# A change to a kernel

A Trainium2 kernel in raw Bass. Each change is traced through the code before it is run; then its result is given, and at the end why.

## The inputs

From the reference program:

~~~python
D_MODEL = 1024
BATCH = 1
SEQ = 512
DEPTH = 2
N_EVEN = (DEPTH + 1) // 2
N_ODD = DEPTH // 2
GLA_HEADS = 4
GLA_DK = 64
GLA_DV = 128
GLA_GATE_RANK = 16
GLA_GATE_TAU = 16.0
GLA_CHUNK = 64
DSA_HEADS = 4
DSA_HEAD_DIM = 128
IDX_HEADS = 8
IDX_DIM = 64
DSA_TOPK = 256
POOL_WINDOWS = (2, 4, 8, 16)
POOL_GROUPS = 4
POOL_CH = 128
SB_HEADS = 4
SB_HEAD_DIM = 128
BLOCK_Q = 128
ROPE_THETA = 10000.0
NORM_EPS = 1e-6
D_FF = ((8 * D_MODEL + 3 * 256 - 1) // (3 * 256)) * 256
AB_SPLITS = (GLA_HEADS * GLA_DK, GLA_HEADS * GLA_DK, GLA_HEADS * GLA_DV, GLA_GATE_RANK,
             GLA_HEADS * GLA_DV,
             DSA_HEADS * DSA_HEAD_DIM, DSA_HEADS * DSA_HEAD_DIM, DSA_HEADS * DSA_HEAD_DIM,
             IDX_HEADS * IDX_DIM, IDX_DIM, IDX_HEADS)
AB_IN = sum(AB_SPLITS)
D_MIX_AB = GLA_HEADS * GLA_DV + DSA_HEADS * DSA_HEAD_DIM
CD_SPLITS = (POOL_GROUPS * POOL_CH, SB_HEADS * SB_HEAD_DIM, SB_HEADS * SB_HEAD_DIM,
             SB_HEADS * SB_HEAD_DIM)
def setup_inputs(seed=0):
    out = dict(first_inputs(seed))
    for name, value in second_inputs(seed + 1).items():
        if name != "x":
            out[name + "_2"] = value
    for name, value in third_inputs(seed + 2).items():
        if name != "x":
            out[name + "_3"] = value
    return out
def setup_inputs(seed=0):
    import zlib
    import numpy as np
    out = dict(_drawn_inputs(seed))
    spreads = {}
    factors = {'gla_gate_b': 8.0,
     'dsa_q_norm': 3.217,
     'dsa_k_norm': 3.867,
     'ctx_3': 8.0,
     'c_ctx_3': 8.0,
     'b_mod_3': 8.0,
     'g_pre_mix_3': 7.602,
     'g_post_mix_3': 7.729,
     'g_pre_mlp_3': 7.663,
     'g_post_mlp_3': 8.0,
     'ret_decay_logit_3': 8.0,
     'sgu_w_s_3': 3.231,
     'sgu_b_s_3': 8.0,
     'sgu_norm_3': 8.0,
     'w_branch_a_3': 3.412,
     'w_branch_b_3': 3.709}
    for name, (base, spread) in spreads.items():
        noise = np.random.default_rng([zlib.crc32(name.encode()), seed]).standard_normal(out[name].shape)
        drawn = base * np.exp(spread * noise) if base else spread * noise
        out[name] = __import__('jax').numpy.asarray(drawn.astype(out[name].dtype))
    for name, factor in factors.items():
        out[name] = (out[name] * factor).astype(out[name].dtype)
    return out
~~~

## The kernel

This version passes the check below. Parts that the changes do not touch are left out, as marked.

~~~python
from contextlib import ExitStack, contextmanager
import numpy as np
import concourse.bass as bass
from concourse import mybir
F32 = mybir.dt.float32
F32R = mybir.dt.float32r
I32 = mybir.dt.int32
ALU = mybir.AluOpType
ACT = mybir.ActivationFunctionType
AX = mybir.AxisListType
P = 128
S = 512
D = 1024
KD = D // P
# ... lines 15 to 24 left out
RING = 4
SLOT = 8 * P
ADA_RING = 4
POOL = 58
SPLIT_RING = 2
ACT_ROWS = 8
TRIG = (12, 13, 10, 11)
FIRST_ROWS = (0, 2, 4, 6, 8, 14, 16, 18, 20, 22, 24, 26, 28, 34, 36, 38)
# ... lines 33 to 83 left out
def late_constants():
# ... lines 85 to 89 left out
    cols = np.tile(np.arange(64, dtype=np.float32), S // 64)
# ... lines 91 to 105 left out
VECTORS = [
    ("mix_norm", 2 * D), ("ffn_norm", 2 * D), ("ada_b", 2 * 6 * D), ("gla_gate_b", 256), ("gla_out_norm", P),
    ("dsa_q_norm", P), ("dsa_k_norm", P), ("pool_scale", 4 * P), ("sb_q_norm", P), ("sb_k_norm", P),
    ("norm_mix_2", 2 * D), ("norm_ffn_2", 2 * D), ("norm_final_2", D), ("m_conv_w_2", 4 * D), ("m_conv_b_2", D),
    ("m_head_norm_2", D), ("c_b_in_2", 2 * D), ("c_dw_w_2", CONV * D), ("c_dw_b_2", D), ("c_ln_g_2", D),
    ("c_ln_b_2", D), ("c_b_out_2", D), ("f_conv_w_2", 2 * 3 * 2 * FF), ("f_conv_b_2", 2 * 2 * FF),
    ("b_mod_3", 6 * D), ("g_pre_mix_3", D), ("g_post_mix_3", D), ("g_pre_mlp_3", D), ("g_post_mlp_3", D),
# ... lines 113 to 118 left out
STAGES = [
    ("iq", "feat", 4, 8), ("ik", "feat", 1, 8), ("dv", "tok", 4, 8), ("gv", "tok", 4, 8), ("gq", "feat", 2, 8),
# ... lines 121 to 132 left out
STAGE = {s[0]: s for s in STAGES}
# ... lines 134 to 148 left out
def projection_keys():
    keys = []
    for name, kind, tiles, _ in STAGES:
        keys += [(name, t) for t in range(tiles)]
        if name == "ik":
            keys += [("iw", t) for t in range(NB)] + [("glow", 0)]
        if name == "mqk":
# ... lines 156 to 162 stand in the diff
    for t in range(1, 10):
        k += [("stat_d", t - 1)] if t <= 8 else []
        k += [("rot_d", t - 2)] if t >= 2 else []
    k += [("kdt", t) for t in range(2)] + [("att", h) for h in range(4)]
# ... lines 167 to 172 left out
    k += [("ss", 1), ("bc", 1), ("ss", 2), ("bc", 2)]
    k += [("stat_s", t) for t in range(8)] + [("z", 0, j) for j in range(NB)]
    for slot in range(SB_SLOTS):
# ... lines 176 to 180 left out
    k += [("ss", 3), ("bc", 3), ("ss", 4), ("bc", 4)]
    k += [("acol", 0)]
    for slot in range(10):
# ... lines 184 to 190 left out
    k += [("ss", 5), ("bc", 5), ("ss", 6), ("bc", 6), ("ssc", 0), *(("dw", t) for t in range(KD)), ("lnm", 0), ("lnv", 0), ("ss", 7), ("bc", 7)]
    k += [("ss", 8), ("ss", 9), ("bc", 9), ("bc", 8)]
# ... lines 193 to 200 left out
    k += [("ht", half, b) for half in range(2) for b in range(4)]
# ... lines 202 to 230 left out
        self.banks, self.full_sem, self.empty_sem = banks, full, empty
# ... lines 232 to 238 left out
    def filled(self, key):
        return self.full_sem, self.number[key] + 1
    def emptied(self, key):
        n = self.number[key]
        return self.empty_sem[n % RING], n // RING + 1
class Chip:
    def __init__(self, nc, ctx, dram):
        self.dram = dram
        def sb(name, shape, dt=F32):
            return ctx.enter_context(nc.sbuf_tensor(name, shape, dt))
        def sem(name):
            return ctx.enter_context(nc.semaphore(name))
# ... lines 251 to 254 left out
        with ExitStack() as rows:
            self.ada = rows.enter_context(nc.sbuf_tensor("ada_ring", [P, (ADA_RING - 1) * D], F32))
            self.cond = rows.enter_context(nc.sbuf_tensor("cond", [P, 2 * D], F32))
        self.late_r = sb("late_rounded", [P, (ADA_RING + 1) * D], F32R)
        self.sq_const = sb("squares", [P, len(SQUARES) * P])
        self.other = sb("others", [P, sum(v.shape[1] for v in other_constants().values())])
        self.vec = sb("vectors", [P, NV])
# ... lines 262 to 265 left out
        self.mod = sb("mod", [P, 4 * 48])
        self.gain = sb("gain", [P, 9 * 8])
        self.acc = sb("ada_acc", [P, 8])
        self.small = sb("small", [P, 208])
# ... lines 270 to 278 left out
        with ExitStack() as mlstm:
            mlstm.enter_context(nc.sbuf_tensor("below_m_lo", [P, (KD + 36) * S], F32))
# ... lines 281 to 287 left out
        self.sgu_w = self.cond[:, 3 * S:4 * S]
        self.sgu_b = self.cond[:, 2 * S:3 * S]
        banks = [ctx.enter_context(nc.psum_tensor(n, [P, RING, S], F32)) for n in ("proj_banks", "mix_banks")]
        self.proj = Ring(banks[0], sem("proj_full"), [sem(f"proj_empty{i}") for i in range(RING)], projection_keys())
        self.mix = Ring(banks[1], sem("mix_full"), [sem(f"mix_empty{i}") for i in range(RING)], mixing_keys())
        self.landed = [sem(f"w_landed{i}") for i in range(RING)]
        self.first_rows = [sem(f"first_row{i}") for i in range(len(FIRST_ROWS))]
        self.ada_landed = [sem(f"ada_landed{i}") for i in range(ADA_RING)]
# ... lines 296 to 302 stand in the diff
            "p_head", "hm_ready", "hsq_ready", "den_abs", "u_ready", "u_centred", "u_sq", "u_normed", "u_act",
            "x_ready", "r_normed", "ctx_sq", "ctx_scaled", "hc_ready", "final_sq", "final_summed", "final_sum", "vs_var", "vs_std", "vs_ready", "lg_abs", "lg_ready", "table_arg", "table_ready",
            "pr_ready", "sgu_ready", "branch_hi", "branch_lo", "merged", "relu_ready", "mlp_raw", "mlp_hi", "mlp_mid", "grow_diag", "y_sq", "y_root", "x_new", "h10_root", "h10_diag", "h10_hi", "h10_raw", "h10_lo", "out_ready", "out_stored",
        )}
        self.first_chunk, n = {}, 0
        self.first_split, m = {}, 0
        for s in STAGES:
            self.first_chunk[s[0]] = n
# ... lines 311 to 314 left out
    def T(self, i, n=1):
        return self.pool[:, i * S:(i + n) * S]
    def X(self, k):
        return self.x[:, k * S:(k + 1) * S]
    def H(self, k):
        return self.h[:, k * S:(k + 1) * S]
    def ada_slot(self, row):
        q = row % ADA_RING
        if q < ADA_RING - 1:
            return self.ada[:, q * D:(q + 1) * D]
        return self.cond[:, D:2 * D] if row < 80 else self.T(56, 2)
    def ada_has_landed(self, row):
        return self.ada_landed[row % ADA_RING], 16 * (row // ADA_RING + 1)
    def last_mid(self, n, raw=None, rows=None):
        raw, rows = raw or self.relu_raw, rows or self.ada
# ... lines 330 to 334 left out
    def late_tile(self, i):
        src = self.ada if i < 4 else self.cond
        return src[:, (i % 4) * S:(i % 4 + 1) * S]
# ... lines 338 to 359 left out
    def ctx(self, k):
        return self.ada[:, k * CTX:(k + 1) * CTX]
    def q_scale(self, h):
        return self.small[:, 192 + NB * h:192 + NB * (h + 1)]
# ... lines 364 to 405 left out
    def x_scale(self, t):
        return self.small[:, 196 + t:197 + t]
    def y_bias(self, t, n=1):
        return self.small[:, 200 + t:200 + t + n]
    def x_bias(self, t):
        return self.small[:, 204 + t:205 + t]
# ... lines 412 to 424 left out
    def const(self, name):
        at = 0
        for k, v in other_constants().items():
            if k == name:
                return self.other[:, at:at + v.shape[1]]
            at += v.shape[1]
        raise KeyError(name)
    def v(self, name, k=0, n=1):
        return self.vec[:, VCOL[name] + k:VCOL[name] + k + n]
    def m(self, layer, part, k=0, n=1):
        at = 48 * layer + 8 * part + k
        return self.mod[:, at:at + n]
    def g(self, use, k=0, n=1):
        return self.gain[:, 8 * use + k:8 * use + k + n]
    def slot(self, chunk):
        i = chunk % RING
        return self.w[:, i * SLOT:(i + 1) * SLOT]
# ... lines 442 to 449 left out
    def link(self, ins):
        self.done(ins, self.chain)
    def done(self, ins, sem):
        ins.then_inc(sem, 1)
        self.eng.wait_ge(sem, self.next(sem))
# ... lines 455 to 459 left out
MODULATED = {0: (0, 0, 0, 1), 1: (1, 0, 3, 2), 2: (2, 1, 0, 3), 3: (3, 1, 3, 4), 9: (4, 2, 0, 6), 10: (5, 2, 3, 7)}
NORM_OF = {stage: r for r, stage in NORM_AFTER.items()}
PLAIN = {4: ("norm_mix_2", 0), 5: ("norm_ffn_2", 0), 6: ("norm_mix_2", 8), 7: ("norm_ffn_2", 8)}
PLAIN_SPLIT = (4, 5, 7)
SQ0, RSTD = 44, 54
def stat_count(norm):
    return norm if norm < 9 else norm - 1
def h_count(norm, k):
# ... lines 468 to 478 stand in the diff
    for stage in STAGES:
        name, kind, tiles, kt = stage
        first, total = c.first_chunk[name], chunks_of(stage)
        if kt == FT:
            split = c.first_split[name]
            with sp.Fori(0, 2) as i:
                for q in range(12):
                    sp.wait_ge(s["w_split"], i * 12 + (split + q - RING + 1))
                    w = pieces(kt)[q % 3] * P
                    src = d["w_" + name][bass.ds(i * 4 + q // 3, 1)].rearrange("o p f -> p (o f)")[:, (q % 3) * SLOT:(q % 3) * SLOT + w]
                    sp.dma_start(c.slot(first + q)[:, 0:w], src).then_inc(c.landed[(first + q) % RING], 16)
            continue
        looped = kind in ("loop", "branch")
# ... lines 492 to 499 stand in the diff
            use0 = proj.number[(name, 0)]
            with sp.Fori(1, total // RING) as i:
                for q in range(RING):
                    if name in SPLIT:
                        sp.wait_ge(s["w_split"], RING * (i - 1) + (c.first_split[name] + q + 1))
                    else:
                        sp.wait_ge(proj.full_sem, use0 + (RING // per) * (i - 1) + q // per + 1)
                    sp.dma_start(c.slot(first + q), d["w_" + name][bass.ds(i * RING + q, 1)].rearrange("o p f -> p (o f)")) \
                        .then_inc(c.landed[(first + q) % RING], 16)
    for t in range(NB):
        for p in range(2):
            sp.wait_ge(s["out_ready"], 2 * t + p + 1)
            sp.dma_start(d["out"][t * P:(t + 1) * P, p * S:(p + 1) * S], c.late_tile(4 * p + t)).then_inc(s["out_stored"], 16)
    sp.wait_ge(s["out_stored"], 16 * KD)
def chunk_use(c, chunk):
    name = [s[0] for s in STAGES if c.first_chunk[s[0]] <= chunk][-1]
    if name in SPLIT:
        return c.sem["w_split"], c.first_split[name] + chunk - c.first_chunk[name] + 1
    _, kind, tiles, kt = STAGE[name]
    n = chunk - c.first_chunk[name]
# ... lines 520 to 525 left out
def gpsimd_program(nc, pool, c):
    d, s = c.dram, c.sem
    row = lambda ap: ap.partition_broadcast(P)
    pool.dma_start(c.cond[:, 0:D], row(d["c"])).then_inc(s["c_loaded"], 16)
    for dst, src in (
        (c.T(31).bitcast(I32), row(d["positions"])),
        (c.wsmall[:, :], d["w_small"]), (c.gate_up[:, :], d["gla_gate_up"]), (c.m_bias[:, :], d["m_bias"]),
    ):
        pool.dma_start(dst, src).then_inc(s["setup"], 16)
    def modulation(first, count):
        dram = first + len(FIRST_ROWS)
        for q in range(ADA_RING):
            if first > 0:
                pool.wait_ge(s["ada_used"], first + q - ADA_RING + 1)
            pool.dma_start(c.ada_slot(first + q), d["ada"][dram + q]).then_inc(c.ada_landed[q], 16)
        with pool.Fori(1, count // ADA_RING) as i:
            for q in range(ADA_RING):
# ... lines 543 to 550 stand in the diff
    ):
        pool.dma_start(dst, src).then_inc(s["late"], 16)
    pool.wait_ge(s["gla_ready"], 2)
    modulation(32, 48)
    pool.wait_ge(*c.proj.filled(("up0", 2 * FT - 1)))
    pool.dma_start(c.pool_w, d["pool_w"]).then_inc(s["pool_loaded"], 16)
    pool.wait_ge(s["ada_used"], 80)
    pool.dma_start(c.cond[:, 0:D], row(d["c_3"])).then_inc(s["cond_loaded"], 16)
    pool.dma_start(c.cond[:, D:2 * D], row(d["c_ctx_3"])).then_inc(s["cond_loaded"], 16)
    modulation(80, 48)
    pool.wait_ge(s["m_lo_ready"], KD)
    pool.dma_start(c.ada[:, 0:KD * CTX].rearrange("p (k t) -> p k t", k=KD), d["ctx"].rearrange("(k p) t -> p k t", p=P)).then_inc(s["ctx_loaded"], 16)
    pool.wait_ge(*c.proj.filled(("dn2", 7)))
    for t in range(KD):
        for n, k in enumerate(range(CONV - PE_TAPS[t], CONV)):
# ... lines 566 to 569 left out
    pool.wait_ge(*c.mix.filled(("ss", 9)))
# ... lines 571 to 581 left out
def tensor_program(nc, pe, c):
    s, proj, mix, T, H, X = c.sem, c.proj, c.mix, c.T, c.H, c.X
    mm = nc.tensor.matmul
    def open_bank(ring, key):
        pe.wait_ge(*ring.may_fill(key))
        return ring.bank(key)
    def feature_tile(name, t, rhs, n=S, ready=None):
        bank = open_bank(proj, (name, t))
        per = pieces(STAGE[name][3])
        k = 0
        for q, size in enumerate(per):
            chunk = c.first_chunk[name] + t * len(per) + q
            pe.wait_ge(*c.chunk_landed(chunk))
            for i in range(size):
                if ready is not None:
                    pe.wait_ge(*ready(k))
                last = mm(bank[:, 0:n], c.slot(chunk)[:, i * P:(i + 1) * P], rhs(k), start=k == 0, stop=k == sum(per) - 1)
                k += 1
        last.then_inc(proj.full_sem, 1)
    def first_pair(name, r, lo):
        split0 = c.first_split[name]
        keep_clock(open_bank(proj, (name, 0)))
        for k in range(KD):
            pe.wait_ge(s["h_rounded"], 8 * SPLIT_NORMS.index(r) + k + 1)
            w = slice(k * P, (k + 1) * P)
# ... lines 607 to 612 left out
        for t in range(2):
            for k in range(KD):
                pe.wait_ge(s["h_ready"], h_count(r, k))
                last = mm(proj.bank((name, t)), c.hi(split0 + t)[:, k * P:(k + 1) * P], lo(k), start=False, stop=k == KD - 1)
            last.then_inc(proj.full_sem, 1)
    def pair_step(name, k, hi, lo, first=0):
# ... lines 619 to 627 left out
    def split_loop(name, hi, lo, ready, norm=None, started=False):
# ... lines 629 to 631 left out
        def four_tiles(i, first=0):
            for j in range(first, 4):
# ... lines 634 to 636 left out
                for q, size in enumerate(per):
                    n = j * len(per) + q
                    pe.wait_ge(s["w_split"], i * (4 * len(per)) + (split0 + n + 1))
                    for b in range(size):
                        if j == 0 and ready is not None and ready(k) is not None:
                            pe.wait_ge(*ready(k))
# ... lines 643 to 658 left out
        bank, n = open_bank(proj, (name, t)), c.first_split[name] + t
# ... lines 660 to 683 left out
    def token_tiles(name, part, lhs, toks=4, between=None):
        for q in range(4):
            chunk = c.first_chunk[name] + 4 * part + q
# ... lines 687 to 697 left out
    def sum_squares(key, ready, tile, count, n=S, first=0, end=None):
        bank = open_bank(mix, key) if first == 0 else mix.bank(key)
        for k in range(first, end or count):
            pe.wait_ge(*ready(k))
            last = mm(bank[:, 0:n], c.square("ones"), tile(k), start=k == 0, stop=k == count - 1)
        if end is None:
# ... lines 704 to 710 left out
    def norm(r):
        n = stat_count(r)
        if r > 0:
            keep_clock(open_bank(mix, ("ss", r)))
# ... lines 715 to 723 left out
        if r > 0:
            keep_clock(open_bank(mix, ("bc", r)))
        pe.wait_ge(s["rstd_ready"], r + 1)
        spread_rows(r, 1)
    def row_sums(r, squares, first, last):
        bank = (open_bank(mix, ("ss", r)) if first else mix.bank(("ss", r)))[0:4, 0:P]
        for j in range(NB):
            ins = mm(bank, c.const("pick")[:, 4 * j:4 * j + 4], squares[:, j * P:(j + 1) * P], start=first and j == 0,
# ... lines 732 to 734 left out
    def spread_rows(r, at):
        bank = open_bank(mix, ("bc", r))
        for j in range(NB):
            last = mm(bank[:, j * P:(j + 1) * P], c.const("sel")[0:4, j * P:(j + 1) * P], T(RSTD)[0:4, at * P:(at + 1) * P], start=True, stop=True)
        last.then_inc(mix.full_sem, 1)
    def swap(key, name, src):
        mm(open_bank(mix, key), c.square(name), src, start=True, stop=True).then_inc(mix.full_sem, 1)
    def h_ready(r):
        return lambda k: (s["h_ready"], h_count(r, k))
    def h_tok(k, t):
        return c.h[:, k * S + t * P:k * S + (t + 1) * P]
# ... lines 746 to 757 stand in the diff
                bank = open_bank(proj, ("iw", n))
                for k in range(KD):
                    last = mm(bank[:, 0:8], h_tok(k, n), c.wsmall[:, 32 * k + 16:32 * k + 24], start=k == 0, stop=k == 7)
                last.then_inc(proj.full_sem, 1)
            bank = open_bank(proj, ("glow", 0))
            for k in range(KD):
                last = mm(bank[0:16, :], c.wsmall[:, 32 * k:32 * k + 16], H(k), start=k == 0, stop=k == 7)
            last.then_inc(proj.full_sem, 1)
    def value_half(n):
        q, half = n // 2, n % 2
        chunk = c.first_chunk["dv"] + q
        pe.wait_ge(*c.chunk_landed(chunk))
        for t in range(2 * half, 2 * half + 2):
# ... lines 771 to 775 left out
    pe.wait_ge(s["iq_ready"], 5)
# ... lines 777 to 790 left out
    for name in ("gq", "gk"):
        for t in range(STAGE[name][2]):
            feature_tile(name, t, H)
    def gla_transpose(t):
        if t == 0:
            pe.wait_ge(s["gla_ready"], 2)
        bank = open_bank(mix, ("kdt", t))
# ... lines 798 to 800 left out
    def gla_scores(h):
        bank, r = open_bank(mix, ("att", h)), 64 * (h % 2)
        for n in range(NB):
            w = slice(n * P, (n + 1) * P)
# ... lines 805 to 808 left out
        bank = open_bank(mix, ("kv", t, e))
# ... lines 810 to 819 left out
        bank = open_bank(mix, ("o", h))
# ... lines 821 to 830 left out
        bank = proj.bank(("gr", t)) if half else open_bank(proj, ("gr", t))
# ... lines 832 to 863 left out
    for t in range(10):
# ... lines 865 to 875 left out
        if 2 <= t <= 5:
            pe.wait_ge(s["head_normed"], t - 1)
# ... lines 878 to 891 left out
    pe.wait_ge(s["head_roped"], 8)
# ... lines 893 to 931 left out
    def stick_scores(h):
        pe.wait_ge(s["head_normed"], 4 + h + 1)
# ... lines 934 to 937 left out
    def stick_sums(h):
        pe.wait_ge(s["sp_ready"], h + 1)
        sp = T(34 + 3 * (h % 2), 3)
# ... lines 941 to 952 left out
        bank = open_bank(mix, ("sb", h))
# ... lines 954 to 963 left out
        if slot in SB_SCORES:
            stick_scores(SB_SCORES[slot])
        if slot in SB_SUMS:
            stick_sums(SB_SUMS[slot])
        if slot in SB_VALUES:
# ... lines 969 to 977 left out
        bank, squares = open_bank(mix, ("stat_s", t - 1)), T(20 + (t - 1) % 2)
# ... lines 979 to 1005 left out
        bank = open_bank(proj, key)
# ... lines 1007 to 1011 left out
    bank = open_bank(mix, ("acol", 0))
    for j in range(NB):
        last = nc.tensor.transpose(bank[:, 4 * j:4 * j + 4], T(29)[0:4, j * P:(j + 1) * P], c.square("ident")[0:4, 0:4])
# ... lines 1015 to 1072 left out
        bank = open_bank(mix, ("dw", t - 1))
# ... lines 1074 to 1106 left out
    for t in range(9):
        if t < 8:
            if t == 0:
                pe.wait_ge(s["h_ready"], h_count(9, KD - 1))
# ... lines 1111 to 1120 left out
    pe.wait_ge(s["head_roped"], 16)
# ... lines 1122 to 1148 left out
        bank = open_bank(mix, ("grow", n))
# ... lines 1150 to 1160 left out
        bank = open_bank(mix, ("four", t))
# ... lines 1162 to 1166 left out
        bank = open_bank(mix, ("sgu", t))
# ... lines 1168 to 1174 left out
    with pe.Fori(0, 4) as i:
        for j in range(12):
# ... lines 1177 to 1180 left out
            at, count = ((0, KD), (0, KD), (0, KD), (0, 4), (4, 2), (6, 2))[g]
# ... lines 1182 to 1190 left out
    def token_stage(name, hi, lo, held, ready=None):
        chunks, first = STAGE[name][3] // 2, c.first_split[name]
        def products(n, part, q, t, whole=None):
# ... lines 1194 to 1196 left out
            for i in range(2):
                k, w = 2 * q + i, slice(i * S, (i + 1) * S)
                if part == 0 and t == 0 and ready is not None and ready(k) is not None:
                    pe.wait_ge(*ready(k))
# ... lines 1201 to 1203 left out
        for part in range(2):
            for q in range(chunks if part == 0 else chunks - 2):
                n = chunks * part + q
                pe.wait_ge(s["w_split"], first + n + 1)
# ... lines 1208 to 1213 left out
        pe.wait_ge(s["w_split"], first + 2 * chunks)
# ... lines 1215 to 1220 left out
    def half_turned(half):
        pe.wait_ge(s["h10_diag"], 2 * half + 2)
        for b in range(4):
            bank = open_bank(mix, ("ht", half, b))
            for k in range(2 * b, 2 * b + 2):
                for t in range(2 * half, 2 * half + 2):
                    at = k % 2 * 256 + t % 2 * P
                    last = mm(bank[:, at:at + P], X(k)[:, t * P:(t + 1) * P], c.token_scale(t), start=True, stop=True)
            last.then_inc(mix.full_sem, 1)
    def half_pair(half):
        cols = slice(256 * half, 256 * (half + 1))
        for k in range(KD):
            pe.wait_ge(s["h10_hi"], KD * half + k + 1)
# ... lines 1234 to 1240 left out
        for k in range(KD):
            pe.wait_ge(s["h10_lo"], KD * half + k + 1)
            for t in range(2):
                last = mm(proj.bank(("upr", t))[:, cols], c.first_up(t)[0][:, k * P:(k + 1) * P], c.H_lo(k)[:, cols], start=False,
                          stop=k == KD - 1, skip_group_check=True)
                if half == 1 and k == KD - 1:
                    last.then_inc(proj.full_sem, 1)
    for half in range(2):
        half_turned(half)
        half_pair(half)
# ... lines 1251 to 1253 left out
TRI = (0, 512, 896, 1152, 1280)
RP = (24, 25, 26, 53, 54, 55)
MIXED_M = 12
def scalar_program(nc, act, c):
    s, proj, mix, T, H, X = c.sem, c.proj, c.mix, c.T, c.H, c.X
    st = Steps(act, s["act_chain"])
    def f(out, in_, func, **kw):
        return nc.scalar.activation(out, in_, func, **kw)
    def copy_out(ring, key, dst, func=ACT.Copy, rows=P, n=S, **kw):
        act.wait_ge(*ring.filled(key))
        st.last(f(dst, ring.bank(key)[0:rows, 0:n], func, **kw), ring.emptied(key))
    eps = c.const("eps")
    def root(key, dst, count, n=S):
        copy_out(mix, key, dst, ACT.Sqrt, n=n, scale=1.0 / count, bias=eps)
    def round_h(r, k):
        act.wait_ge(s["h_raw"], 8 * PLAIN_SPLIT.index(r) + k + 1)
        st.done(f(c.norm_hi(r, k), H(k), ACT.Copy), s["h_rounded"])
    def round_chunk(name, n):
        split, chunk = c.first_split[name] + n, c.first_chunk[name] + n
# ... lines 1273 to 1279 left out
    def round_ahead(name, i, j):
        split, chunk = c.first_split[name] + j + SPLIT_RING, c.first_chunk[name] + j + SPLIT_RING
        act.wait_ge(c.landed[chunk % RING], i * 16 + 16 * (chunk // RING + 1))
        st_round(f(c.hi(split), c.slot(chunk), ACT.Copy))
    def round_down(layer):
        for n in range(SPLIT_RING, 3 * KD):
# ... lines 1286 to 1292 left out
            if layer == 3 and n >= 3 * KD - KD:
                k = n - 3 * KD + KD
                act.wait_ge(s["ctx_scaled"], k + 1)
                st.done(f(c.ctx(k), c.ctx(k), ACT.Identity, scale=c.g(6, k), bias=c.m(3, 0, k)), s["hc_ready"])
# ... lines 1297 to 1301 left out
                round_chunk(name, k + SPLIT_RING)
            if k == KD - 1:
                prepare(NORM_OF[name])
            square(NORM_OF[name], k)
    def set_table(func):
# ... lines 1307 to 1313 stand in the diff
            act.wait_ge(s["x_ready"], KD + k + 1)
        st.done(f(T(SQ0 + k), X(k), ACT.Square), s["sq_ready"])
        if r == 8:
            st.done(f(H(k), X(k), ACT.Square, scale=c.v("norm_final_2", k)), s["final_sq"])
# ... lines 1318 to 1321 left out
    def norm(r):
# ... lines 1323 to 1325 left out
                    prepare(r)
                square(r, k)
        act.wait_ge(*mix.filled(("ss", r)))
        ins = f(T(RSTD)[0:4, 0:P], mix.bank(("ss", r))[0:4, 0:P], ACT.Sqrt, scale=1.0 / D, bias=eps[0:4, :])
# ... lines 1330 to 1336 stand in the diff
                round_h(r, k)
    def final_norms():
        act.wait_ge(s["final_sum"], 1)
        both = T(RSTD)[0:4, 2 * P:3 * P]
        f(both, both, ACT.Sqrt, scale=1.0 / D, bias=c.const("eps_squared")[0:4, :]).then_inc(s["final_sum"], 1)
        f(T(RSTD)[0:4, 0:P], mix.bank(("ss", 8))[0:4, 0:P], ACT.Sqrt, scale=1.0 / D, bias=eps[0:4, :]).then_inc(mix.emptied(("ss", 8))[0], 1)
        shift_and_round(9)
    def shift_and_round(r):
        use, layer, part, ready = MODULATED[r]
        act.wait_ge(s["mod_ready"], ready)
        for k in range(KD):
            act.wait_ge(s["xn_ready"], 8 * list(MODULATED).index(r) + k + 1)
            if r in SPLIT_NORMS:
                st.done(f(c.norm_hi(r, k), H(k), ACT.Identity, bias=c.m(layer, part, k)), s["h_rounded"])
            else:
                f(H(k), H(k), ACT.Identity, bias=c.m(layer, part, k)).then_inc(s["h_ready"], 1)
    def head_stat(ring, key, raw, sq, scale=1.0):
# ... lines 1354 to 1360 stand in the diff
    act.wait_ge(s["constants"], 16 * 2)
    norm(0)
# ... lines 1363 to 1372 stand in the diff
        copy_out(proj, ("iw", n), c.small[:, 8 + 8 * n:16 + 8 * n], n=8, scale=(8 ** -0.5) * (64 ** -0.5))
    copy_out(proj, ("glow", 0), T(53)[0:16, :], rows=16)
    n = 0
    for b in range(1, NB):
        for h in range(8):
            if n >= 2:
                act.wait_ge(s["idx_used"], n - 1)
            copy_out(mix, ("idx", b, h), T(20 + n % 2)[:, 0:P * (b + 1)], ACT.Relu, n=P * (b + 1))
            n += 1
    for t in range(4):
        copy_out(proj, ("dv", t), T(34 + t))
    for t in range(2):
        act.wait_ge(*mix.filled(("gate", t)))
        f(T(54 + t), mix.bank(("gate", t)), ACT.Identity, bias=c.v("gla_gate_b", t))
        st.last(f(T(56 + t), mix.bank(("gate", t)), ACT.Abs, bias=c.v("gla_gate_b", t)), mix.emptied(("gate", t)))
    st.link(f(T(56, 2), T(56, 2), ACT.Exp, scale=-1.0))
    st.done(f(T(56, 2), T(56, 2), ACT.Ln, bias=c.const("one")), s["gate_ready"])
    for t in range(4):
        copy_out(proj, ("gv", t), T(30 + t))
    for t in range(2):
        copy_out(proj, ("gq", t), T(26 + t), scale=64 ** -0.5)
    for t in range(2):
        copy_out(proj, ("gk", t), T(28 + t))
    for n in range(2, 4):
        trig(n)
    for t in range(2):
        act.wait_ge(s["span_ready"], t + 1)
# ... lines 1400 to 1403 left out
        last = T(56 + t).rearrange("p (n c) -> p n c", c=CHUNK)[:, :, CHUNK - 1:CHUNK]
        st.done(f(c.small[:, 40 + 8 * t:48 + 8 * t].unsqueeze(2), last, ACT.Exp, scale=1 / 16), s["decay_ready"])
    for t in range(9):
        if 2 <= t < 4:
            act.wait_ge(s["head_normed"], t - 1)
# ... lines 1409 to 1416 left out
    for t in range(2):
        copy_out(mix, ("kdt", t), T(14 + t))
# ... lines 1419 to 1421 left out
    def gla_evict(key):
# ... lines 1423 to 1425 left out
        if kind == "stat_o":
            copy_out(mix, ("stat_o", 0), T(52)[:, 0:P], ACT.Sqrt, n=P, scale=1.0 / P, bias=eps)
        if kind == "gr" and key[2] == 1:
            copy_out(proj, ("gr", t), T(22 + t))
# ... lines 1430 to 1476 left out
    for t in range(9):
        if t < 8:
            if 2 <= t < 4:
                act.wait_ge(s["head_normed"], 4 + t - 1)
# ... lines 1481 to 1499 left out
        st.link(f(l, l, ACT.Exp, scale=-1.0))
        st.done(f(l, l, ACT.Ln, bias=c.const("one")), s["z_ready"])
# ... lines 1502 to 1508 left out
    for slot in range(SB_SLOTS):
# ... lines 1510 to 1516 left out
        if slot in SB_SCORES:
            softplus_parts(SB_SCORES[slot])
        if slot in SB_SUMS:
            stick_weights(SB_SUMS[slot])
        if slot in SB_VALUES:
# ... lines 1522 to 1557 left out
    def round_head(h):
        for k in range(2):
            act.wait_ge(s["mixed"], 4 + 2 * h + k + 1)
            f(c.mout_hi(2 * h + k), H(2 * h + k), ACT.Copy).then_inc(s["m_hi"], 1)
    for slot in range(12):
# ... lines 1563 to 1632 left out
    for k in range(KD):
        act.wait_ge(s["u_normed"], k + 1)
        st.done(f(H(k), T(11 + k), ACT.Silu, scale=c.v("c_ln_g_2", k), bias=c.v("c_ln_b_2", k)), s["u_act"])
        f(c.cout_hi(k), H(k), ACT.Copy).then_inc(s["u_hi"], 1)
# ... lines 1637 to 1653 left out
    for t in range(8):
        if t >= 2:
            act.wait_ge(s["head_roped"], 8 + t - 1)
# ... lines 1657 to 1666 left out
        for n, (at, width) in enumerate(TABLES):
# ... lines 1668 to 1711 left out
    def gate_tiles(i, last=False):
# ... lines 1713 to 1729 left out
    gate_tiles(3, last=True)
# ... lines 1731 to 1734 left out
        st.link(f(c.y_bias(0, NB), c.y_stat(0, 0, NB), ACT.Identity, scale=1.0 / D, bias=eps))
    def root_token(stage, t, junk):
        square_token(stage, 1, t, junk)
        st.done(f(c.y_scale(t), c.y_stat(1, t), ACT.Sqrt, scale=1.0 / D, bias=c.y_bias(t)), s["y_root"])
# ... lines 1739 to 1744 left out
        st.done(f(c.x_scale(t), c.x_stat(1, t), ACT.Sqrt, scale=1.0 / D, bias=c.x_bias(t)), s["h10_root"])
# ... lines 1746 to 1749 left out
    def round_half(half):
        use, layer, part, ready = MODULATED[10]
        cols = slice(256 * half, 256 * (half + 1))
        if half == 0:
            act.wait_ge(s["mod_ready"], ready)
        for k in range(KD):
            act.wait_ge(*mix.filled(("ht", half, k // 2)))
# ... lines 1757 to 1780 left out
    def relu_tiles(i, last=False):
# ... lines 1782 to 1823 left out
TAPS_BEFORE = [sum(PE_TAPS[:t]) for t in range(KD + 1)]
PAD = S + CONV - 1
def diagonal(c, t, n):
    at = (TAPS_BEFORE[t] + n) * P
# ... lines 1828 to 1831 left out
def vector_program(nc, dve, c):
    s, proj, mix, T, H, X, small = c.sem, c.proj, c.mix, c.T, c.H, c.X, c.small
    st = Steps(dve, s["dve_chain"])
    v = nc.vector
    def tt(out, a, b, op):
        return v.tensor_tensor(out, a, b, op)
# ... lines 1838 to 1843 left out
    def ada_row(row, cond, column):
        dve.wait_ge(*c.ada_has_landed(row))
        w = c.ada_slot(row)
        v.tensor_tensor_reduce(w, w, cond, 1.0, 0.0, ALU.mult, ALU.add, column).then_inc(s["ada_used"], 1)
# ... lines 1848 to 1852 left out
    def add_bias(layer, first, n, bias, at):
        cols = c.mod[:, 48 * layer + first:48 * layer + first + n]
        st.link(tt(cols, cols, c.v(bias, at + first, n), ALU.add))
# ... lines 1856 to 1867 left out
    def inverse_root(r):
        dve.wait_ge(*mix.emptied(("ss", r)))
        st.done(v.reciprocal(T(RSTD)[0:4, P:2 * P], T(RSTD)[0:4, 0:P]), s["rstd_ready"])
# ... lines 1871 to 1881 left out
    def scale_tiles(r):
        dve.wait_ge(*mix.filled(("bc", r)))
        rstd = mix.bank(("bc", r))
        for k in range(KD):
            if r in MODULATED:
                st.done(stt(H(k), X(k), c.g(MODULATED[r][0], k), rstd, ALU.mult, ALU.mult), s["xn_ready"])
            else:
                name, at = PLAIN[r]
# ... lines 1890 to 1892 left out
                else:
                    ins.then_inc(s["h_ready"], 1)
                    dve.wait_ge(s["h_ready"], h_count(r, k))
        dve.sem_inc(*mix_release(mix, ("bc", r)))
        if r in SPLIT_NORMS:
            for k in range(KD):
                dve.wait_ge(s["h_rounded"], 8 * SPLIT_NORMS.index(r) + k + 1)
                hi = c.norm_hi(r, k).bitcast(F32)
                if r in MODULATED:
                    use, layer, part, _ = MODULATED[r]
                    ins = stt(c.norm_lo(r, k), H(k), c.m(layer, part, k), hi, ALU.add, ALU.subtract)
                else:
                    ins = tt(c.norm_lo(r, k), H(k), hi, ALU.subtract)
                ins.then_inc(s["h_ready"], 1)
                dve.wait_ge(s["h_ready"], h_count(r, k))
    def rest_chunk(name, n):
        split, chunk = c.first_split[name] + n, c.first_chunk[name] + n
# ... lines 1910 to 1912 left out
    def rest_ahead(name, i, j):
        split, chunk = c.first_split[name] + j + SPLIT_RING, c.first_chunk[name] + j + SPLIT_RING
# ... lines 1915 to 1922 left out
    def residual(stage, gate=None, bias=None, after=None):
        r = [r for r in NORM_AFTER if NORM_AFTER[r] == stage][0]
        for k in range(KD):
# ... lines 1926 to 1934 left out
            elif bias is not None:
                ins = stt(X(k), proj.bank(key), bias(k), X(k), ALU.add, ALU.add)
# ... lines 1937 to 1943 left out
    def rotation_table(n):
# ... lines 1945 to 1948 left out
        st.link(ts(T(42), T(42), ROUND, ALU.add, ROUND, ALU.subtract))
        st.link(stt(out, T(42), -TURN[0], T(41), ALU.mult, ALU.add))
        st.link(stt(out, T(42), -TURN[1], out, ALU.mult, ALU.add))
        st.link(stt(out, T(42), -TURN[2], out, ALU.mult, ALU.add))
# ... lines 1953 to 1968 stand in the diff
        rotation_table(n)
    dve.wait_ge(s["trig_ready"], 2)
    st.link(ts(T(13), T(13), c.const("sign_i"), ALU.mult))
    def rotate(key, dst, src, cos, sin, tmp, sem):
        dve.wait_ge(*mix.filled(key))
        st.last(tt(tmp, mix.bank(key), sin, ALU.mult), mix.emptied(key))
        st.link(tt(dst, src, cos, ALU.mult))
        st.done(tt(dst, dst, tmp, ALU.add), sem)
    for t in range(5):
        rotate(("rot_i", t), T(t), T(5 + t), T(12), T(13), T(31), s["iq_ready"])
# ... lines 1979 to 1981 left out
    for b in range(1, NB):
# ... lines 1983 to 1985 left out
        for h in range(8):
            rel, w = T(20 + n % 2), small[:, 8 + 8 * b + h:9 + 8 * b + h]
            dve.wait_ge(*mix.emptied(("idx", b, h)))
            if h == 0:
                st.link(ts(score[:, 0:P * b], rel[:, 0:P * b], w, ALU.mult))
                st.done(stt(score[:, P * b:width], rel[:, P * b:width], w, c.square("causal_neg"), ALU.mult, ALU.add), s["idx_used"])
            else:
                st.done(stt(score[:, 0:width], rel[:, 0:width], w, score[:, 0:width], ALU.mult, ALU.add), s["idx_used"])
            n += 1
    top8 = small[:, 120:128]
# ... lines 1996 to 2005 left out
    dve.wait_ge(s["gate_ready"], 1)
    for t in range(2):
# ... lines 2008 to 2013 left out
        st.done(tt(g.rearrange("p (n c) -> p n c", c=CHUNK), bn[:, :, CHUNK - 1:CHUNK].broadcast_to([P, NCH, CHUNK]),
                   bn, ALU.subtract), s["span_ready"])
# ... lines 2016 to 2018 left out
    for t in range(2):
        dve.wait_ge(s["decay_ready"], t + 1)
# ... lines 2021 to 2024 left out
        st.done(tt(T(26 + t), T(26 + t), e[3], ALU.mult), s["gla_ready"])
# ... lines 2026 to 2119 left out
    def ada_in_loop(i, q, layer, ctx):
# ... lines 2121 to 2128 left out
        v.tensor_tensor_reduce(w, w, c.cond[:, 0:D], 1.0, 0.0, ALU.mult, ALU.add, c.acc[:, q:q + 1]).then_inc(s["ada_used"], 1)
        dve.wait_ge(s["ada_used"], i * 4 + row + 1)
    def ada_columns(i, layer, ctx):
        done = 11 * (layer - 1)
        for n in range(2 if ctx else 1):
            to = 48 * layer if n == 0 else 3 * 48
            v.tensor_copy(c.mod[:, bass.ds(i * 4 + to, 4)], c.acc[:, 4 * n:4 * n + 4]).then_inc(s["ada_copied"], 1)
# ... lines 2136 to 2184 left out
    def pooled(g):
        dve.wait_ge(*proj.emptied(("cu", g)))
        src = T(g)
        for n in range(g + 1):
            sh, dst = 2 ** n, T(4 + n % 2)
            st.link(tt(dst[:, sh:S], src[:, sh:S], src[:, 0:S - sh], ALU.add))
            st.link(v.tensor_copy(dst[:, 0:sh], src[:, 0:sh]))
            src = dst
# ... lines 2193 to 2209 left out
    def softplus(h):
        z, sp = T(28 + 3 * (h % 2), 3)[:, 0:TRI[4]], T(34 + 3 * (h % 2), 3)[:, 0:TRI[4]]
# ... lines 2212 to 2230 left out
    for slot in range(SB_SLOTS):
        if slot < 8:
            rest_s(8 + slot + SPLIT_RING)
        if slot in SB_SUMS:
            stick_left(SB_SUMS[slot])
        if slot in SB_SOFT:
            softplus(SB_SOFT[slot])
        if slot in SB_VALUES:
# ... lines 2239 to 2255 left out
        bank = proj.bank(("mqk", t))
# ... lines 2257 to 2318 left out
    for slot in range(12):
# ... lines 2320 to 2430 left out
    def final_norms():
        both = T(RSTD)[0:4, 2 * P:3 * P]
        dve.wait_ge(*mix.filled(("ss", 9)))
        st.link(ts(both, mix.bank(("ss", 8))[0:4, 0:P], EPS, ALU.mult))
        tt(both, both, mix.bank(("ss", 9))[0:4, 0:P], ALU.add).then_inc(s["final_sum"], 1)
        dve.wait_ge(s["final_sum"], 2)
        dve.sem_inc(*mix_release(mix, ("ss", 9)))
        st.done(v.reciprocal(T(RSTD)[0:4, 3 * P:4 * P], both), s["rstd_ready"])
        dve.wait_ge(*mix.emptied(("ss", 8)))
        st.done(v.reciprocal(T(RSTD)[0:4, P:2 * P], T(RSTD)[0:4, 0:P]), s["rstd_ready"])
        scale_tiles(9)
        dve.wait_ge(*mix.filled(("bc", 8)))
        for k in range(KD):
            st.done(stt(X(k), X(k), c.v("norm_final_2", k), mix.bank(("bc", 8)), ALU.mult, ALU.mult), s["x_ready"])
        dve.sem_inc(*mix_release(mix, ("bc", 8)))
# ... lines 2446 to 2455 left out
    own, before, after = (T(at, 2)[:, 0:width] for at, width in TABLES)
# ... lines 2457 to 2499 left out
    for t in range(2):
        key = ("sgu", t)
        dve.wait_ge(*mix.filled(key))
        for g in range(2):
            r = slice(64 * g, 64 * g + 64)
            bias = c.sgu_b[r, (2 * t + g) * P:(2 * t + g + 1) * P].unsqueeze(1).broadcast_to([64, NB, P])
# ... lines 2506 to 2525 left out
    def branch_tiles(i, last=False):
        for n in range(2):
# ... lines 2528 to 2530 left out
            for g in range(3):
# ... lines 2532 to 2534 left out
                dst = out if g == 0 else T(30)
                tt(dst, proj.banks[:, u % RING, :], T(24 + 3 * n + g), ALU.mult).then_inc(proj.empty_sem[u % RING], 1)
# ... lines 2537 to 2548 left out
    branch_tiles(3, last=True)
    def rest_to(name, n, parts):
        dve.wait_ge(s["w_rounded"], c.first_split[name] + n + 1)
        hi, lo = parts
        tt(lo, c.slot(c.first_chunk[name] + n), hi.bitcast(F32), ALU.subtract).then_inc(s["w_split"], 1)
# ... lines 2554 to 2567 left out
    def split_half(half):
        use, layer, part, _ = MODULATED[10]
        for b in range(4):
            dve.wait_ge(s["h10_hi"], KD * half + 2 * b + 2)
# ... lines 2572 to 2575 left out
            dve.sem_inc(*mix_release(mix, ("ht", half, b)))
            for k in range(2 * b, 2 * b + 2):
                cols = slice(256 * half, 256 * (half + 1))
# ... lines 2579 to 2601 left out
    def square_tiles(i, last=False):
        for j in range(4):
# ... lines 2604 to 2612 left out
            at = i * (4 * S)
# ... lines 2614 to 2677 left out
def lay_out(a):
# ... lines 2679 to 2704 left out
    small = np.concatenate([ab[:, 1024:1040], ab[:, 3664:3672], mw[:, 3072:3080]], 1)
# ... lines 2706 to 2733 left out
~~~

## The check

Each version is built for the chip and then run in the instruction-level simulator with its race detector on. The run must end, and the outputs must be finite and agree with the reference within bounds. A version can fail by a data race, a semaphore race, a deadlock, NaN or inf, wrong values, a read of memory that it has not written, or a refusal by the build. The simulator fills memory that was never written with NaN and refuses most reads of bytes that still belong to an earlier tile.

## Change 1, to the kernel above

~~~diff
--- before.py
+++ after.py
@@ -156,7 +156,7 @@
             keys += [("mi", 0), ("mf", 0)]
     return keys
 def mixing_keys():
-    k = [("ss", 0), ("bc", 0)]
+    k = [("ss", 0), ("bc", 0), ("shifts", 0)]
     k += [("rot_i", t) for t in range(5)]
     k += [("idx", b, h) for b in range(1, NB) for h in range(8)]
     k += [("gate", t) for t in range(2)]
@@ -296,7 +296,7 @@
         self.sem = {n: sem(n) for n in (
             "x_loaded", "c_loaded", "constants", "squares_in", "setup", "late", "pool_loaded", "dft_loaded", "cond_loaded", "ctx_loaded", "late_tables", "act_chain", "dve_chain",
             "sq_summed", "rstd_ready", "cond_ready", "pos_ready", "trig_ready", "ada_used", "ada_copied", "ada_first", "mod_ready", "sq_ready", "xn_ready", "h_ready",
-            "iq_ready", "idx_used", "gate_ready", "span_ready", "decay_ready", "gla_ready", "head_normed", "head_roped",
+            "x_rest_loaded", "shift_ready", "iq_ready", "idx_used", "gate_ready", "span_ready", "decay_ready", "gla_ready", "head_normed", "head_roped",
             "state_ready", "gla_var", "gr_ready", "mixed", "max_ready", "p_ready", "pn_ready",
             "gla_hi", "gla_lo", "dsa_hi", "pool_hi", "sb_hi", "m_hi", "m_lo_ready", "u_hi", "u_lo", "merged_hi", "merged_lo", "pooled", "z_ready", "k_scaled", "sp_ready", "lw_ready", "w_ready", "wneg_ready",
             "diag_ready", "convolved", "conv_init", "conv_act", "mid_raw", "mid_rounded", "mid_ready", "w_rounded", "w_split", "w_used", "h_raw", "h_rounded", "m_gate", "m_rows", "m_guard", "e_arg", "e_ready",
@@ -468,11 +468,12 @@
     return 8 * (norm if norm < 8 else norm - 1) + k + 1
 def sync_program(nc, sp, c):
     d, s = c.dram, c.sem
-    for dst, src in ((c.other, d["others"]), (c.vec, d["vectors"])):
-        sp.dma_start(dst[:, :], src).then_inc(s["constants"], 16)
-    sp.dma_start(c.x[:, :].rearrange("p (k t) -> p k t", k=KD), d["x"].rearrange("(k p) t -> p k t", p=P)).then_inc(s["x_loaded"], 16)
-    for r in range(ACT_ROWS, len(FIRST_ROWS)):
-        sp.dma_start(c.T(FIRST_ROWS[r], 2), d["ada"][r]).then_inc(c.first_rows[r], 16)
+    sp.dma_start(c.other[:, :], d["others"]).then_inc(s["constants"], 16)
+    for half in range(2):
+        k = slice(half * KD // 2, (half + 1) * KD // 2)
+        sp.dma_start(c.x[:, :].rearrange("p (k t) -> p k t", k=KD)[:, k, :], d["x"].rearrange("(k p) t -> p k t", p=P)[:, k, :]) \
+            .then_inc(s[("x_loaded", "x_rest_loaded")[half]], 16)
+    sp.dma_start(c.vec[:, :], d["vectors"]).then_inc(s["constants"], 16)
     proj = c.proj
     def load(stage, n, chunk):
         sp.dma_start(c.slot(chunk), d["w_" + stage][n]).then_inc(c.landed[chunk % RING], 16)
@@ -492,8 +493,13 @@
         for n in range(RING if looped else total):
             if first + n >= RING:
                 sp.wait_ge(*chunk_use(c, first + n - RING))
+            if RING <= first + n < RING + 3:
+                sp.wait_ge(*c.mix.filled(("shifts", 0)))
             load(name, n, first + n)
             if first + n == 1:
+                for r in range(ACT_ROWS):
+                    sp.dma_start(c.T(FIRST_ROWS[r], 2), d["ada"][r]).then_inc(c.first_rows[r], 16)
+            if first + n == 3:
                 sp.dma_start(c.sq_const[:, :], d["squares"]).then_inc(s["squares_in"], 16)
         if looped:
             per = len(pieces(kt))
@@ -543,8 +549,8 @@
                 pool.wait_ge(s["ada_used"], i * ADA_RING + (first + q - ADA_RING + 1))
                 pool.dma_start(c.ada_slot(first + q), d["ada"][bass.ds(i * ADA_RING + (dram + q), 1)].rearrange("o p f -> p (o f)")) \
                     .then_inc(c.ada_landed[q], 16)
+    pool.wait_ge(c.first_rows[-1], 16)
     pool.wait_ge(c.first_rows[ACT_ROWS - 1], 16)
-    pool.wait_ge(c.first_rows[-1], 16)
     modulation(0, 32)
     for dst, src in (
         (c.sgu_norm[:, :], row(d["sgu_norm"])), (c.small[:, 0:8], row(d["decay"])),
@@ -746,12 +752,20 @@
     pe.wait_ge(s["constants"], 16 * 2)
     norm(0)
     pe.wait_ge(s["squares_in"], 16)
-    for t in range(6):
-        if t < 5:
-            feature_tile(*(("iq", t) if t < 4 else ("ik", 0)), H, ready=h_ready(0))
-        if t >= 1:
-            pe.wait_ge(*proj.emptied(("iq", t - 1) if t < 5 else ("ik", 0)))
-            swap(("rot_i", t - 1), "swap32", T(5 + t - 1))
+    for t in range(3):
+        feature_tile("iq", t, H, ready=(lambda k: (s["xn_ready"], k + 1)) if t == 0 else None)
+    pe.wait_ge(s["shift_ready"], 1)
+    bank = open_bank(mix, ("shifts", 0))
+    for t in range(3):
+        for k in range(KD):
+            last = mm(bank[:, t:t + 1], c.slot(c.first_chunk["iq"] + t)[:, k * P:(k + 1) * P], c.m(0, 0, k), start=k == 0, stop=k == KD - 1)
+    last.then_inc(mix.full_sem, 1)
+    feature_tile("iq", 3, H, ready=h_ready(0))
+    for t in range(1, 6):
+        if t == 4:
+            feature_tile("ik", 0, H)
+        pe.wait_ge(*proj.emptied(("iq", t - 1) if t < 5 else ("ik", 0)))
+        swap(("rot_i", t - 1), "swap32", T(5 + t - 1))
         if t == 4:
             pe.wait_ge(s["setup"], 16 * 4)
             for n in range(NB):
@@ -1307,7 +1321,7 @@
         st.link(f(c.small[:, 160:161], eps, func))
     def square(r, k):
         if r == 0:
-            act.wait_ge(s["x_loaded"], 16)
+            act.wait_ge(s["x_loaded" if k < KD // 2 else "x_rest_loaded"], 16)
         elif r in NORM_AFTER:
             act.wait_ge(*proj.emptied((NORM_AFTER[r], k)))
         else:
@@ -1330,7 +1344,7 @@
         ins.then_inc(mix.emptied(("ss", r))[0], 1)
         if r in SPLIT_UP:
             round_chunk(SPLIT_UP[r], 1)
-        if r in MODULATED:
+        if r in MODULATED and r > 0:
             shift_and_round(r)
         elif r in SPLIT_NORMS:
             for k in range(KD):
@@ -1354,7 +1368,7 @@
         act.wait_ge(*ring.filled(key))
         f(raw, ring.bank(key), ACT.Copy, scale=scale)
         st.last(f(sq, ring.bank(key), ACT.Square), ring.emptied(key))
-    for r in range(ACT_ROWS):
+    for r in range(ACT_ROWS, len(FIRST_ROWS)):
         act.dma_start(T(FIRST_ROWS[r], 2), c.dram["ada"][r]).then_inc(c.first_rows[r], 16)
     act.wait_ge(s["c_loaded"], 16)
     st.done(f(c.cond[:, 0:D], c.cond[:, 0:D], ACT.Silu), s["cond_ready"])
@@ -1363,10 +1377,18 @@
     def trig(n):
         act.wait_ge(s["pos_ready"], n + 1)
         st.done(f(T(TRIG[n]), T(TRIG[n]), ACT.Sin), s["trig_ready"])
+    act.wait_ge(s["shift_ready"], 1)
+    act.wait_ge(*proj.filled(("iq", 2)))
+    for k in range(KD):
+        f(H(k), H(k), ACT.Identity, bias=c.m(0, 0, k)).then_inc(s["h_ready"], 1)
+    shifts = c.small[:, 176:179]
+    copy_out(mix, ("shifts", 0), shifts, n=3)
+    act.wait_ge(s["setup"], 16 * 4)
+    for t in range(3):
+        copy_out(proj, ("iq", t), T(5 + t), ACT.Identity, bias=shifts[:, t:t + 1])
     for n in range(2):
         trig(n)
-    act.wait_ge(s["setup"], 16 * 4)
-    for t in range(5):
+    for t in range(3, 5):
         key = ("iq", t) if t < 4 else ("ik", 0)
         copy_out(proj, key, T(5 + t))
     for n in range(NB):
@@ -1953,16 +1975,21 @@
         if phase:
             st.link(ts(out, out, phase, ALU.add))
         st.done(ts(out, out, 3.1415925, ALU.min, -3.1415925, ALU.max), s["pos_ready"])
+    def first_rows(first, end):
+        for r in range(first, end):
+            dve.wait_ge(c.first_rows[r], 16)
+            at = FIRST_ROWS[r]
+            st.link(v.tensor_tensor_reduce(T(at, 2), T(at, 2), c.cond[:, 0:D], 1.0, 0.0, ALU.mult, ALU.add, c.mod[:, r:r + 1]))
     dve.wait_ge(s["cond_ready"], 1)
-    for r, at in enumerate(FIRST_ROWS):
-        if r == len(FIRST_ROWS) - 2:
-            inverse_root(0)
-        dve.wait_ge(c.first_rows[r], 16)
-        st.link(v.tensor_tensor_reduce(T(at, 2), T(at, 2), c.cond[:, 0:D], 1.0, 0.0, ALU.mult, ALU.add, c.mod[:, r:r + 1]))
+    first_rows(ACT_ROWS, len(FIRST_ROWS))
     dve.wait_ge(s["constants"], 16 * 2)
-    add_bias(0, 0, 16, "ada_b", 0)
+    add_bias(0, 8, 8, "ada_b", 0)
     gains(0, 0, 1, "mix_norm", 0)
+    inverse_root(0)
     norm(0)
+    first_rows(0, ACT_ROWS)
+    cols = c.mod[:, 0:8]
+    st.done(tt(cols, cols, c.v("ada_b", 0, 8), ALU.add), s["shift_ready"])
     dve.wait_ge(s["setup"], 16 * 4)
     st.link(v.tensor_copy(T(40), T(31).bitcast(I32)))
     for n in range(2):
~~~

### Trace

1. The hunks, in order.
 - `mixing_keys` gains ("shifts", 0) as mix number 2.
 - Two semaphores are added: `x_rest_loaded` and `shift_ready`.
 - SP loads others, then x in two halves, then vec. Ada rows 0..7 follow chunk 1 and the squares follow chunk 3.
 - Loads of chunks 4..6 wait for shifts.
 - Two Pool waits swap places.
 - PE runs iq 0..2 on unshifted H, then a shift product, then iq 3.
 - ACT squares wait per x half, and its `norm(0)` skips the shift.
 - ACT loads rows 8..15.
 - ACT later shifts H, copies shifts to `small[:, 176:179]` and uses them as a bias.
 - DVE reduces rows 8..15 first, does norm 0, then rows 0..7 and `shift_ready`.

2. Ring numbers. ss0=0, bc0=1, shifts=2, rot_i 0..4 = 3..7. PE fills in that order: `norm(0)` gives full counts 1 and 2, the shift product's `last.then_inc(mix.full_sem, 1)` makes 3, and the first swap makes 4, which matches `filled` = number+1. Every later key moves by one, so keys four apart stay four apart and share one empty semaphore. rot_i 1 (4) needs ss0 emptied, rot_i 2 (5) needs bc0, and rot_i 3 (6) needs shifts emptied. ACT empties shifts before it copies iq 0, on which the first swap depends. The `may_fill` body is left out. No printed line names a mix bank by a literal index.

3. Semaphores and space. The printed names plus rings, landing and row semaphores come to roughly 160, against the 256 on the core, of which some are reserved. No new tensor is allocated.

4. x and constants. ACT waits `x_loaded` for k<4 and `x_rest_loaded` for k≥4, each raised by 16 by one DMA. The slices are k 0:4 and 4:8, which together cover x. DVE reads X in `scale_tiles` after `mix.filled(("bc", 0))`, which follows PE, which follows all eight ACT squares. `constants` still reaches 32, and each printed user waits for 32, so the order of the two DMAs does not matter.

5. Are rows and their destinations safe? FIRST_ROWS 0..7 are T0, 2, 4, 6, 8, 14, 16, 18 and rows 8..15 are T20 to T38, two tiles each. T31 (positions), T12/13 (trig), T44.. (squares) and T54 lie outside. Each row has its own semaphore, raised once, and DVE waits on it before the in-place product. ACT writes T5, T6, T7 where rows 2 and 3 lay, but only after `shift_ready`, which DVE raises behind row 7.

6. Modulation columns. Row r writes `mod[:, r]`. `add_bias(0, 8, 8, ...)` touches columns 8..15 with the matching `ada_b` entries, which `gains` (body left out) takes as part 1. Columns 0..7 get `c.v("ada_b", 0, 8)` after rows 0..7. Both orders have DVE wait for 32 on `constants` first. `mod_ready` now rises before the shift exists; its r=0 reader, `shift_and_round(0)`, is skipped, and the replacement waits on `shift_ready`.

7. Does DVE's early order stall? After eight rows it calls `inverse_root(0)`, which waits for ss0 emptied. That needs ACT squares, PE sums and ACT Sqrt; the printed lines of those wait on nothing of DVE beyond what already stood before `inverse_root(0)`. PE then waits `rstd_ready` 1 and spreads, and `scale_tiles(0)` raises `xn_ready` 1..8. Its printed MODULATED branch does not wait for `h_ready`, so DVE proceeds to rows 0..7.

8. PE reads of raw H. iq 0 waits `xn_ready` k+1 for each k, and iq 1 and 2 follow on the same engine. ACT rewrites H in place only after `proj.filled(("iq", 2))`. The Trainium skill states that matmuls start and complete in program order, so full count 3 means all three tiles have finished reading H. ACT's wait on `shift_ready` also follows DVE's writes of H. iq 3 then waits `h_ready` 1..8, which ACT raises once each, so `h_count(0, k)` still agrees.

9. Shift product. For t=0..2, k=0..7 it multiplies the [128,128] fp32 slot by `c.m(0, 0, k)`, [128,1], into `bank[:, t:t+1]`. Does t=1's start destroy column 0? By the Trainium skill's PSUM page, first_mm clears bits over the bank but not data, and group 0 is already closed, so its sum stays. ACT reads only columns 0..2, all written. It reads after full 3, so no engine shares the bank with PE then.

10. Are the weights still in their slots? Chunks 0, 1, 2 sit in slots 0, 1, 2. Their replacements, 4, 5, 6, satisfy `RING <= first + n < RING + 3` and wait for shifts filled. Chunk 7 replaces chunk 3, which the shift product does not read. Squares and rows are issued before chunk 4, so SP's new wait does not hold back anything PE needs for shifts.

11. The ACT bias read. `copy_out(mix, ("shifts", 0), shifts, n=3)` is followed by activations with `bias=shifts[:, t:t+1]`. Without a completion wait that would be a stale read. `st.last` is left out. It is given a semaphore and a target, and the gate code reads T57 in a linked Exp directly after `st.last` wrote it, a pattern that needs last to wait on that target. The bias read is therefore ordered. Columns 176..178 meet no printed early writer (8:40, 40:56, 120:128, 160, 192 and up).

12. Values. iq t is W^T·Hraw + W^T·shift for t=0..2, equal to W^T(Hraw+shift); the shift is constant over tokens and the bias runs per output feature partition. The old copies of iq had no scale. iq 3, ik, iw, glow and later stages read shifted H.

13. Waits in a circle? ACT: shift_ready, iq 2, eight shifts, mix shifts, setup, iq 0..2, trig 0..1, iq 3, ik. PE: iq 0..2, shift_ready, shifts, iq 3 (on `h_ready`), then swap 0 on emptied iq 0. DVE gives pos_ready 1, 2 before waiting on trig. ik opens bank 0 after iq 0 is emptied, with its chunk released by shifts. Each wait points to earlier work.

14. Pool's two waits are both needed either way, and each semaphore reaches 16 without help from Pool's later work.

15. Weighing. No fault survives. The riskiest new access is ACT's in-place shift of H beneath PE's raw reads, closed by `act.wait_ge(*proj.filled(("iq", 2)))`; second is the weight reuse, closed by SP's shifts wait. What remains open is only in unprinted helpers. The forecast is a pass.

Verdict before the run: it passes the check (chance of passing: 85 in 100).

### Result

The version passed the check.

## Why change 1 passed

A near version deadlocked:

~~~text
DeadlockException: Deadlock detected!
simulate(): machine quiescent with 13 timeline(s) still parked — deadlock:
  Core 0: DVE waits for PE, PE waits for DVE.
  The program has branches, so an instruction said to be still to come may never run.
  Core 0: DVE is stuck at I-13327 (TensorScalarPtr, kernel.py:1865): mix_full (Sem105) is 1 and must be >= 2. PE I-1649 (Matmult, kernel.py:744) would add 1, but comes 4 instructions after I-1645, where PE is stuck; 301 more instructions would add to it.
[cut]
~~~

From that version to this one:

~~~diff
--- before.py
+++ after.py
@@ -1986,4 +1986,5 @@
     add_bias(0, 8, 8, "ada_b", 0)
     gains(0, 0, 1, "mix_norm", 0)
+    inverse_root(0)
     norm(0)
     first_rows(0, ACT_ROWS)
~~~

The change deletes the DVE loop that held `inverse_root(0)` under `if r == len(FIRST_ROWS) - 2`. That call is the printed source of the first `rstd_ready` increment. PE's `norm` has `pe.wait_ge(s["rstd_ready"], r + 1)` before `spread_rows(r, 1)`, whose last matmul raises `mix_full`. DVE's `scale_tiles` waits for ("bc", 0), number 1, so for `mix_full` 2.

The near version went to `norm(0)` without the call. The message shows this circle: DVE waits for `mix_full` >= 2 at value 1, which PE I-1649 would raise, while PE is stuck at I-1645 and waits for DVE. The message does not name PE's semaphore. It is likely `rstd_ready`, because I-1649 fits the fourth of the four spreading matmuls that follow that wait.

In the passing version `inverse_root(0)` stands before `norm(0)`. It waits only for ("ss", 0) to be emptied, which ACT does after its Sqrt, so `rstd_ready` reaches 1 and the circle opens. The rule comes from the code: the increment must precede, on DVE's own queue, any DVE wait that depends on PE having seen it. The simulator's pass says nothing about the chip.

The trace in hindsight. Step 7 decided it: it named `inverse_root(0)`, "PE then waits `rstd_ready` 1 and spreads", and `scale_tiles(0)`. It treated the call as one that might come too early, and did not state that removing the old loop had made it essential. Step 6's "`mod_ready` now rises before the shift exists" rests on left-out lines, as does part of step 2 (`may_fill`). Step 11 inferred the left-out `st.last` from the gate code. The pass settles, in the simulator only, the doubts over the bias read, the bank releases and the wait order.

To carry over. When a loop is taken apart and a call buried inside it moves, list the semaphores that call raises and check that it still precedes, on the same engine, every wait that depends through another engine on that increment.
